# A change to a kernel

A Trainium2 kernel in Tile. Each change is traced through the code before it is run; then its result is given, and at the end why.

## The inputs

From the reference program:

~~~python
D_MODEL = 1024
BATCH = 1
SEQ = 512
DEPTH = 1
CHUNK = 64
BAND_CHUNKS = 9
ATTN_HEADS = 8
HEAD_DIM = 64
ATTN_WIDTH = ATTN_HEADS * HEAD_DIM
POOL_WINDOWS = (2, 4, 8, 16)
POOL_GROUPS = len(POOL_WINDOWS)
POOL_WIDTH = D_MODEL // 2
POOL_GROUP_DIM = POOL_WIDTH // POOL_GROUPS
MAX_REL_DIST = 256
N_REL = 2 * MAX_REL_DIST + 1
D_FF = 2816
CONV_WIDTH = 3
N_BRANCH = 2
IN_WIDTH = 3 * ATTN_WIDTH + POOL_WIDTH + N_BRANCH * D_MODEL
EPS = 1e-6
D_MIX = D_MODEL
D_PLE = 256
DA = D_MIX // 2
HA = 4
DA_V = DA // HA
DA_QK = DA_V // 2
DB = D_MIX - DA
HB = 16
DB_H = DB // HB
D_IN = 3 * DA + 3 * DB
GRID_W = 64
WIN_R = 8
WIN_C = 16
Q_COLS = 16
K_COLS = 32
ROPE_THETA = 10000.0
Q_BLOCK = 128
NEG = -1e30
N_GROUPS = 4
EXPERTS_PER_GROUP = 8
N_EXPERTS = N_GROUPS * EXPERTS_PER_GROUP
TOP_K = 2
D_EXPERT = 512
MOE_BLOCK = 128
_drawn_inputs = setup_inputs
def setup_inputs(seed=0):
    out = dict(first_inputs(seed))
    for name, value in second_inputs(seed + 1).items():
        if name != "x":
            out[name + "_2"] = value
    return out
def setup_inputs(seed=0):
    import zlib
    import numpy as np
    out = dict(_drawn_inputs(seed))
    spreads = {}
    factors = {'b_gate': 7.363,
     'rel_bias': 3.162,
     'conv_b': 3.314,
     'g_mix_2': 3.873,
     'g_qa_2': 4.955,
     'g_ka_2': 4.646,
     'lam_q1_2': 3.019,
     'g_sub_2': 5.012,
     'g_qb_2': 8.0,
     'g_kb_2': 8.0,
     'rpb_2': 5.716,
     'g_ffn_2': 3.219,
     'g_plg_2': 32.985,
     'g_ple_2': 35.725}
    for name, (base, spread) in spreads.items():
        noise = np.random.default_rng([zlib.crc32(name.encode()), seed]).standard_normal(out[name].shape)
        drawn = base * np.exp(spread * noise) if base else spread * noise
        out[name] = __import__('jax').numpy.asarray(drawn.astype(out[name].dtype))
    for name, factor in factors.items():
        out[name] = (out[name] * factor).astype(out[name].dtype)
    return out
~~~

## The kernel

This version passes the check below. Parts that the changes do not touch are left out, as marked.

~~~python
import math
from collections import deque
from contextlib import ExitStack
import numpy as np
import concourse.bacc as bacc
import concourse.bass as bass
import concourse.tile as tile
from concourse import bass_utils, mybir
F32 = mybir.dt.float32
F32R = mybir.dt.float32r
AF = mybir.ActivationFunctionType
OP = mybir.AluOpType
AX = mybir.AxisListType
PSUM = bass.MemoryType.PSUM
P = 128
S = 512
D = 1024
KC = D // P
D_FF = 2816
NF = D_FF // P
NEG = -1e30
EPS = 1e-6
LAM_INIT = 0.8 - 0.6 * math.exp(-0.3 * 0)
N_EXP = 32
SLOTS = 64
RING_A, RING_B, ONCE = 8, 4, 4
# ... lines 27 to 35 stand in the diff
def _tiles(w, order):
    k, n = w.shape
    t = w.reshape(k // P, P, n // P, P)
    ks = np.array([a for a, _ in order])
    ms = np.array([b for _, b in order])
    t = t[ks, :, ms, :]
    t = t.reshape(-1, 8, P, P).transpose(0, 2, 1, 3)
    return np.ascontiguousarray(t.reshape(-1, P, 8 * P))
def _m_major(k, ms):
    return [(kk, m) for m in ms for kk in range(k)]
def _k_major(k, ms):
    return [(kk, m) for kk in range(k) for m in ms]
_COLS = {}
def _col_layout():
    at = 0
# ... lines 51 to 59 left out
def _cst_layout():
    at = 0
    for name, n in (
        ("ident", 128), ("tri", 128), ("iota64", 64), ("invc", 64), ("b64", 8),
# ... lines 64 to 69 left out
def _constants():
    f = np.float32
    c = {}
    c["ident"] = np.eye(P, dtype=f)
# ... lines 74 to 88 left out
def _na_index():
    r, cl, kr, kc = np.meshgrid(np.arange(8), np.arange(16), np.arange(8), np.arange(32), indexing="ij")
    res = []
    for j in (0, 1, 3):
        c = 16 * j + cl
        cs = np.clip(c - 8, 0, 48)
# ... lines 95 to 102 left out
def _layout(inputs):
# ... lines 104 to 108 left out
    pT = a["p_2"][0, 0].T
    L["pT"] = np.ascontiguousarray(pT.reshape(2, P, S).transpose(1, 0, 2))
    def cols(v):
        return v.reshape(-1, P).T
# ... lines 113 to 115 left out
    parts = {
# ... lines 117 to 120 left out
        "gsub": cols(a["g_sub_2"][0]), "gqb": cols(np.tile(a["g_qb_2"][0], 4)), "gkb": cols(np.tile(a["g_kb_2"][0], 4)),
# ... lines 122 to 138 left out
    ao, po = a["w_attn_out"][0], a["w_pool_out"][0]
# ... lines 140 to 142 left out
    at = []
# ... lines 144 to 146 left out
    at = []
# ... lines 148 to 160 left out
def _r(ap):
    return ap.bitcast(F32)
# ... lines 163 to 171 left out
def _drain(gen):
    for _ in gen:
        pass
class Prog:
    def __init__(self, tc, A, ctx, stop=None):
        self.tc, self.nc, self.A, self.ctx, self.stop = tc, tc.nc, A, ctx, stop
        nc = self.nc
        self.cp = ctx.enter_context(tc.tile_pool(name="cp", bufs=1))
        self.base = ExitStack()
        self.ring = self.base.enter_context(tc.tile_pool(name="ring", bufs=4))
        self.hls = [self.base.enter_context(tc.tile_pool(name="hl", bufs=2))]
        self.nk = self.base.enter_context(tc.tile_pool(name="nk", bufs=2))
# ... lines 184 to 197 left out
        self.ident = self.cst("ident")
        self.ones = self.cp.tile([P, P], F32, name="ones")
# ... lines 200 to 207 left out
    def psum(self, mm, at):
        if self.psx is not None:
            self.psx.close()
        self.psx = ExitStack()
        self.n_mm = mm
        self.pd = self.psx.enter_context(self.tc.tile_pool(name=f"pd{mm}", bufs=mm, space=PSUM))
        self.pa = self.psx.enter_context(self.tc.tile_pool(name=f"pa{mm}", bufs=at, space=PSUM))
    def name(self, s):
        self.n += 1
        return f"{s}_{self.n}"
    def ps(self, tag="mm", shape=(P, S)):
        pool = self.pd if tag == "mm" else self.pa
        return pool.tile(list(shape), F32, tag=tag, name=self.name(tag))
    def stream(self, name, fine=0):
        ap = self.A[name]
        raws, halves = {}, {}
        def load(i):
            if i not in raws:
                raws[i] = self.ring.tile([P, 1024], F32, tag="raw", name=self.name("raw"))
                for s in (slice(0, 512), slice(512, 1024)) if i < fine else (slice(0, 1024),):
                    self.nc.sync.dma_start(raws[i][:, s], ap[i][:, s])
            return raws[i]
        def half(i, pin=False):
            if i not in halves:
                halves[i] = self.split_w(load(i), i < fine, pin)
            return halves[i]
# ... lines 234 to 240 left out
        tile_of.load = load
        tile_of.half = half
        return tile_of
    def split_w(self, raw, fine=False, pin=False):
        hl = self.hls[self.nhl // 2 % len(self.hls)]
        self.nhl += 1
        hi = hl.tile([P, 8, P], F32R, tag="wh", name=self.name("wh"))
        lo = hl.tile([P, 8, P], F32R, tag="wl", name=self.name("wl"))
        h2, l2 = hi.rearrange("p a b -> p (a b)"), lo.rearrange("p a b -> p (a b)")
        for s in (slice(0, 512), slice(512, 1024)) if fine else (slice(0, 1024),):
            i = self.nc.scalar.copy(h2[:, s], raw[:, s])
            j = self.nc.vector.tensor_sub(l2[:, s], raw[:, s], _r(h2)[:, s])
            if pin:
# ... lines 254 to 259 stand in the diff
        mm(out, w[0], x[1], start=False, stop=False)
        mm(out, w[1], x[0], start=False, stop=last)
    def dense(self, w, x, jobs, group=1, hooks=None, spare=0):
        jobs, tags = list(jobs), ["mm"] * min(group, self.n_mm) + ["at"] * (max(group - self.n_mm, 0) + spare)
        while jobs:
            now, jobs = jobs[:group], jobs[group:]
            pss = [self.ps(tags.pop(0) if tags else "mm") for _ in now]
            for h, s in enumerate(HALVES if hooks else (FULL,)):
                for k in range(now[0][1]):
                    xk = [t[:, s] for t in x(k)]
                    for (t0, n, _), ps in zip(now, pss):
                        self.mm3(ps[:, s], w(t0 + k), xk, k == 0, k == n - 1)
                        yield 650.0
# ... lines 273 to 275 left out
            for (_, _, put), ps in zip(now, pss):
                put(ps)
    def dense_halves(self, w, x, jobs, hook):
        pss = [self.ps() for _ in jobs]
# ... lines 280 to 286 left out
    def dense_tok(self, w, x, t0, put):
        pv = [self.ps() for _ in range(3)] + [self.ps("at")]
        mm = self.nc.tensor.matmul
        for k in range(KC):
            wr = w.row(t0 + 4 * k, 4)
            for b in range(4):
                xh, xl = (t[:, b * P : (b + 1) * P] for t in x(k))
                mm(pv[b], xh, wr[0], start=k == 0, stop=False)
                mm(pv[b], xl, wr[0], start=False, stop=False)
                mm(pv[b], xh, wr[1], start=False, stop=k == KC - 1)
                yield 650.0
        for b in range(4):
            put(b, pv[b])
    def dense_pairs(self, w, x, t0, put, tags, hooks=(None, None)):
        mm = self.nc.tensor.matmul
        for h in range(2):
            pv = [self.ps(t) for t in tags[h]]
            for k in range(KC):
                wr = w.row(t0 + 4 * k, 4)
                for i, ps in enumerate(pv):
                    xh, xl = (t[:, (2 * h + i) * P : (2 * h + i + 1) * P] for t in x(k))
# ... lines 308 to 314 left out
    def split(self, src, hi, lo, scale=None):
# ... lines 316 to 322 left out
    def scaled(self, at, name, c, n=1):
# ... lines 324 to 326 left out
    def ssq(self, pool=None, acc=None):
        nc, pool = self.nc, pool or self.nk
        if acc is None:
            acc = pool.tile([P, S], F32, tag="sqacc", name=self.name("sqacc"), bufs=1)
        last = {}
        def add(chunk, c, s=FULL):
# ... lines 333 to 342 left out
            ps = self.ps("at")[:, : s.stop - s.start]
# ... lines 344 to 347 left out
    def ssq_cols(self, by_token):
        nc, sums, sqs = self.nc, {}, []
        def add(chunk, c, s):
            if c == 0:
                sums[s.start] = self.ps("at")
            n = s.stop - s.start
            if c % 2 == 0:
                sqs.append(self.nk.tile([P, S], F32, tag="sq", name=self.name("sq"), bufs=3))
# ... lines 356 to 366 left out
            ps = self.ps("at")
# ... lines 368 to 374 left out
    def rstd(self, out, ps, n, pool=None, exact=False, tmp=None, unit=1.0, pin=False, behind=False):
# ... lines 376 to 382 left out
        nc.scalar.activation(out, out, AF.Exp, scale=-0.5)
# ... lines 384 to 391 left out
    def bridge(self, h, src, g, resid, xh, xl, gname, add=None, between={}):
# ... lines 393 to 420 left out
        ps = self.ps("at")
# ... lines 422 to 424 left out
    def block1(self):
        tc, nc, A = self.tc, self.nc, self.A
        self.hlx, ctx, first = ExitStack(), ExitStack(), ExitStack()
        self.hls.append(self.hlx.enter_context(tc.tile_pool(name="hl2", bufs=2, side="right")))
        mid = first.enter_context(tc.tile_pool(name="mid1", bufs=4, side="right"))
        big = ctx.enter_context(tc.tile_pool(name="big1", bufs=3))
        wk = first.enter_context(tc.tile_pool(name="wk1", bufs=2))
# ... lines 432 to 435 left out
        def A_(tag, n, name):
            return wk.tile([P, n], F32, tag=tag, name=name, bufs=2)
        w = self.stream("w_in", 1)
        xh, xl = bigt("xh"), bigt("xl")
        xc = []
        warm = self.ps("at")
# ... lines 442 to 453 left out
        add, done = self.ssq()
# ... lines 455 to 468 left out
        _drain(self.dense(w, x, [(m * 8, KC, put_qk(m)) for m in range(8)], group=3))
        _drain(self.dense_tok(w, x, 64, lambda b, ps: nc.scalar.activation(v[:, b], ps, AF.Copy, scale=r1t[:, b : b + 1])))
# ... lines 471 to 488 left out
                sc = self.ps("at")
# ... lines 490 to 502 left out
        def attention():
            both, prs = [], {0: scores(0)}
            yield 4000.0
            for h in range(8):
# ... lines 507 to 509 left out
                pr, pTs = prs.pop(h), []
                for kb in range(4):
                    pt = self.ps("at")
# ... lines 513 to 515 left out
                    pT = A_(f"p{kb}", n, f"pT{h}_{kb}")
# ... lines 517 to 520 left out
                if h % 2:
                    po = self.ps("at")
# ... lines 523 to 530 left out
        hb = wk.tile([P, 16], F32, tag="hb", name="hb", bufs=1)
# ... lines 532 to 534 left out
        def put_u(g):
            def put(ps):
                W = POOL_W[g]
                up = wk.tile([P, 16 + S], F32, tag="up", name=f"up{g}")
# ... lines 539 to 541 left out
                while sh < W:
                    nxt = wk.tile([P, 16 + S], F32, tag="win", name=f"win{g}_{sh}")
# ... lines 544 to 559 left out
        def side():
# ... lines 561 to 565 left out
        _drain(fill)
        self.log_exp_set()
        ph, pl = midt("ph", F32R), midt("pl", F32R)
# ... lines 569 to 572 left out
            ps = self.ps("at")
# ... lines 574 to 586 left out
        for m in range(KC):
            for j, (hi, lo) in enumerate(((oh, ol), (ph, pl))):
                _drain(self.dense(w, lambda k: (hi[:, k], lo[:, k]), [(m * 8 + j * 4, 4, put_y(m, j))]))
# ... lines 590 to 593 left out
        add, done = self.ssq()
# ... lines 595 to 603 left out
        _drain(self.dense(w, y, jobs[:5], group=3))
# ... lines 605 to 611 left out
        self.xhl = lambda i: (xp.tile([P, KC, S], F32R, tag="xh", name=f"xh{i}"), xp.tile([P, KC, S], F32R, tag="xl", name=f"xl{i}"))
# ... lines 613 to 615 left out
    def ffn(self):
        tc, nc, A = self.tc, self.nc, self.A
        ctx = ExitStack()
        act = ctx.enter_context(tc.tile_pool(name="act2", bufs=12))
        wk = ctx.enter_context(tc.tile_pool(name="wk2", bufs=2))
        xh, xl = self.xhl(1)
        add, done = self.ssq_cols(False)
# ... lines 623 to 662 left out
        def put_f(half, m):
            def put(ps, s=FULL):
                if half == 0:
                    nc.scalar.copy(f[:, m], ps)
# ... lines 667 to 670 left out
        for half in range(2):
            jobs = [(m * 16 + j * 8, KC, put_up(m, j)) for m in range(half * 11, half * 11 + 11) for j in range(2)]
            for n, _ in enumerate(self.dense(wu, lambda k: (xh[:, k], xl[:, k]), jobs, group=3, hooks=None if half else hooks, spare=0 if half else 2)):
# ... lines 674 to 679 left out
            if not half:
                _drain(self.dense(wd, a, jobs, group=3))
        _drain(self.dense(wd, a, jobs[:6], group=3))
        self.gp = self.scaled(8, "nffnpost", -0.5 / D, 8)
        rp = self.rp = self.nk.tile([P, S], F32, tag="r", name="rfp")
        self.dense_halves(wd, a, jobs[6:], lambda: self.rstd(rp[:, HALVES[0]], donef(HALVES[0]), D))
        self.rstd(rp[:, HALVES[1]], donef(HALVES[1]), D)
        ctx.close()
    def ple(self, T, gp):
        nc = self.nc
        t = self.mp.tile([P, 4, D], F32, name="plew", tag="hnh")
        w, pT = t[:, 0:2].rearrange("p a (b c) -> p (a b) c", c=P), t[:, 2].rearrange("p (b s) -> p b s", s=S)
        nc.sync.dma_start(pT, self.A["pT"])
        for i in range(2):
            nc.sync.dma_start(t[:, i], self.A["w_ple"][i])
        yield
        self.pn = []
        sums = self.rple = T("rple", tag="xs", bufs=1, pool=gp)
        for m in range(KC):
            if m % 4 == 0:
# ... lines 700 to 706 stand in the diff
            else:
                sq = T(f"plq{m}")
                nc.scalar.activation(sq, ps, AF.Square)
# ... lines 710 to 716 stand in the diff
        tc, nc, A = self.tc, self.nc, self.A
        left, right, work, first = ExitStack(), ExitStack(), ExitStack(), ExitStack()
        pv = left.enter_context(tc.tile_pool(name="pv3", bufs=1))
        mid = left.enter_context(tc.tile_pool(name="mid3", bufs=2))
        op = work.enter_context(tc.tile_pool(name="op3", bufs=1))
        wk = work.enter_context(tc.tile_pool(name="wk3", bufs=2))
        xh, xl = self.xhl(2)
        add, done = self.ssq_cols(True)
        w = self.stream("w_in2")
        bridge = lambda h, between={}: self.bridge(h, self.f, self.gp, self.xT, xh, xl, "gmix", None, between)
        w.half(0)
        bridge(0, {0: lambda: w.half(1, True), 2: lambda: w.half(2, True)})
        oh, ol = ({1: op.tile([P, 4, S], F32R, name=n + "1")} for n in ("oh", "ol"))
        def midt(n, dt=F32):
            return mid.tile([P, 4, S], dt, tag="mid", name=n)
        def T(n, name, dt=F32):
            return hp[0].tile([P, n], dt, tag="t", name=name, bufs=5)
        def H(tag, name, bufs=2):
            return hp[0].tile([P, S], F32, tag=tag, name=name, bufs=bufs)
        def one(name, n=1, bufs=1):
            return wk.tile([P, n], F32, tag=name.split("_")[0], name=name, bufs=bufs)
        ropeg = wk.tile([P, 384], F32, tag="rope", name="rope", bufs=1)
# ... lines 739 to 742 left out
        c2 = -0.5 / D
        gqb = self.scaled(25, "gqb", 32.0 ** -0.5 * -0.5 / 32)
        gkb = self.scaled(26, "gkb", -0.5 / 32)
        turn = {}
        for i in range(2):
            g = ropeg[:, 256 + 64 * i : 320 + 64 * i]
            t = wk.tile([P, 2, 4, 64], F32, tag=f"turn{i}", name=f"turn{i}", bufs=1)
            for o in range(2):
                for f, c in ((0, 1.0), (1, 1.0 if o else -1.0)):
                    nc.vector.scalar_tensor_tensor(
                        t[:, f, :, 32 * o : 32 * o + 32], rope[:, f], c * (-0.5 if i else 0.5 * 64.0**-0.5) / 64,
                        g[:, 32 * (o ^ f) : 32 * (o ^ f) + 32].unsqueeze(1).to_broadcast([P, 4, 32]), OP.mult, OP.mult,
                    )
            turn[i] = t
        sums, r2t, ebs = one("sums", 4), one("r2t", 4), {n: one(f"eb{n}", 4) for n in (32, 64)}
# ... lines 758 to 763 left out
        def after0():
# ... lines 765 to 767 left out
            hp.append(first.enter_context(tc.tile_pool(name="hp3", bufs=2, side="right")))
# ... lines 769 to 773 left out
        waiting = deque()
        def heads(name, n, finish, tables=None):
            k = S // n
            v = lambda t: t.rearrange("p (h d) -> p h d", d=n)
            def put(h, pss):
# ... lines 779 to 791 left out
                for i, ps in enumerate(pss):
                    y = H("hy", f"y{name}{h}{i}", 3)
                    nc.vector.tensor_mul(v(y), v(ps), q[:, i * k : (i + 1) * k].unsqueeze(2).to_broadcast([P, k, n]))
                    if tables is not None:
                        cs, sn = (tables[:, f, 2 * h + i].unsqueeze(1).to_broadcast([P, k, n]) for f in range(2))
# ... lines 797 to 801 left out
                    waiting.append((finish, 2 * h + i, y))
            return put
        def turned(finish, b, y):
            pt = self.ps("at")
# ... lines 806 to 842 left out
        _drain(project([
# ... lines 844 to 856 left out
        def n_scores(c, j):
# ... lines 858 to 868 left out
            for hp in range(2):
                s = T(512, f"s{c}{j}{hp}")
                z = one(f"zb_{c}{j}{hp}", 2, 4)
                sc = self.ps("at")
                for e in range(2):
                    hh = hp * 2 + e
                    hs = slice(32 * hh, 32 * hh + 32)
                    cs = slice(256 * e, 256 * e + 256)
# ... lines 877 to 883 left out
                for e in range(2):
                    cs = slice(256 * e, 256 * e + 256)
# ... lines 886 to 888 left out
        def n_transposes(c, j, ss):
            pT = []
            for half in range(2):
                pt = self.ps("at")
# ... lines 893 to 899 left out
        def n_values(c, j, pT):
            po = self.ps("at")
# ... lines 902 to 931 left out
        _drain(fill)
# ... lines 933 to 939 left out
        def T(n, name, dt=F32):
            return dp.tile([P, n], dt, tag="t", name=name)
# ... lines 942 to 952 left out
                sc = self.ps("at")
# ... lines 954 to 964 left out
            pt = self.ps("at")
# ... lines 966 to 987 left out
            pt = self.ps("at")
# ... lines 989 to 992 left out
        def differential():
# ... lines 994 to 1001 left out
            for n in range(16):
                h, i = n // 4, n % 4
                if i == 0:
                    heads[h] = self.ps("at"), one(f"ds_{h}", 4, 2), one(f"dss_{h}", 4, 2)
# ... lines 1006 to 1011 left out
                if i == 3 and norms:
                    _drain(norms.popleft())
# ... lines 1014 to 1016 left out
            _drain(norms.popleft())
# ... lines 1018 to 1025 left out
        _drain(fill)
# ... lines 1027 to 1036 left out
        _drain(out_part(0, 4, put_x))
        left.close()
        self.base.close()
    def first_max(self, pool, out, vals, mx, n, iota, name):
# ... lines 1041 to 1044 left out
        first = pool.tile([P, 4], F32, tag="fm", name=name + "f", bufs=4)
        nc.vector.tensor_reduce(first, c, AX.X, OP.min)
        nc.vector.tensor_tensor(out, c, first.unsqueeze(2).to_broadcast([P, 4, n]), OP.is_equal)
    def open_moe(self):
        tc, nc = self.tc, self.nc
        self.moex = ExitStack()
        mp = self.mp = self.moex.enter_context(tc.tile_pool(name="mp", bufs=1, side="right"))
        self.ringa = self.moex.enter_context(tc.tile_pool(name="ringa", bufs=RING_A, side="right"))
        self.wkx = ExitStack()
        self.wk = self.wkx.enter_context(tc.tile_pool(name="wk4", bufs=1, side="right"))
        self.wrt = self.wk.tile([P, KC, 36], F32, name="wrt")
        nc.gpsimd.dma_start(self.wrt.rearrange("p a b -> p (a b)"), self.A["w_rt"])
        self.loaded, self.experts = 0, {}
        self.hnh = mp.tile([P, 4, D], F32R, name="hnh", tag="hnh")
        self.hnl = mp.tile([P, 4, D], F32R, name="hnl", tag="hnl")
        self.load_pieces(RING_A)
        self.lg = self.ps("at")
        self.sqx = self.wk.tile([P, 2, S], F32, name="sqx")
        self.late, self.lows = [], []
# ... lines 1064 to 1067 left out
        return pool.tile(shape, dt, tag="raw", name=name)
    def load_pieces(self, upto):
        while self.loaded < min(upto, 6 * N_EXP):
            i, self.loaded = self.loaded, self.loaded + 1
            e, n, h = ORDER[i]
            k = 2 if n == "w2_2" else 4
            shape, name = [P, k, 2048 // k], f"{n}_{e}_{h}"
            if i < len(FIRST):
                t = getattr(self, FIRST[i]).tile(shape, F32, tag="raw", name=name)
            else:
                t = self.piece(shape, name)
            self.nc.sync.dma_start(t, self.A[n][e].rearrange("(p h k) n -> h p k n", p=P, k=k)[h])
            self.experts.setdefault(e, {}).setdefault(n, []).append(t)
    def tokens(self, m):
        nc, wk = self.nc, self.wk
# ... lines 1083 to 1098 left out
        def rows():
            pt = self.ps("at")
# ... lines 1101 to 1111 left out
        self.late = [logits, rows]
    def route(self, st):
        tc, nc, A = self.tc, self.nc, self.A
        mp, wk = self.mp, self.wk
        posm = mp.tile([P, 4, N_EXP], F32, name="posm")
        wt = mp.tile([P, 4, N_EXP, 2], F32, name="wt")
# ... lines 1118 to 1120 left out
        def t4(name, n=0):
            return wk.tile([P, 4, n] if n else [P, 4], F32, name=name)
# ... lines 1123 to 1127 left out
        logits, rows = self.late
# ... lines 1129 to 1156 left out
            pp = self.ps("at")
# ... lines 1158 to 1165 left out
        pq = self.ps("at")
# ... lines 1167 to 1188 left out
        nc.vector.tensor_mul(q4(wt[:, :, :, 0]), bg(w8), ogb)
        pc = self.ps("at")
        for a in range(4):
            nc.tensor.matmul(pc[:, :N_EXP], one16, s16[:, a], start=a == 0, stop=a == 3)
        nc.vector.tensor_copy(cnt, pc[:, :N_EXP])
        nc.vector.tensor_reduce(cmax, pc[:, :N_EXP], AX.X, OP.max)
        yield
    def moe(self):
# ... lines 1197 to 1199 left out
        self.ringb = rb.enter_context(tc.tile_pool(name="ringb", bufs=RING_B))
        self.slots = deque([self.ringa] * RING_A + [self.ringb] * RING_B)
        gp = rb.enter_context(tc.tile_pool(name="gp5", bufs=2))
        once = ExitStack()
        self.once = once.enter_context(tc.tile_pool(name="once", bufs=ONCE))
        self.load_pieces(len(FIRST))
        routing = self.route(st)
        next(routing)
        hnh, hnl = self.hnh, self.hnl
        posm, wt, cnt, cmax = st
        HG = 4
        n = HG * SLOTS
        GS, XS = {}, {}
        def onehot(hg, each=None):
            e0 = hg * HG
            GS[hg] = []
            for b in range(4):
                if b and each is not None:
                    next(each)
                g = gp.tile([P, n], F32R, name=f"G{hg}{b}", tag="G", bufs=8)
                nc.vector.tensor_tensor(
                    g.rearrange("p (e s) -> p e s", e=HG), self.cst("iota64").unsqueeze(1).to_broadcast([P, HG, SLOTS]),
                    posm[:, b, e0 : e0 + HG].unsqueeze(2).to_broadcast([P, HG, SLOTS]), OP.is_equal,
                )
                GS[hg].append(g)
        def gather(hg):
            if hg not in GS:
                onehot(hg)
# ... lines 1228 to 1247 stand in the diff
        wk = ctx.enter_context(tc.tile_pool(name="wk5", bufs=2, side="right"))
# ... lines 1249 to 1299 stand in the diff
                nc.scalar.copy(ys, py[other])
# ... lines 1301 to 1315 stand in the diff
                ns = slice(nn * S, nn * S + S)
                self.split(y[:, ns], Yh[:, ns], Yl[:, ns])
# ... lines 1318 to 1325 stand in the diff
            cf = late[0].tile([P, N_EXP], F32, tag="cf", name="cf", bufs=1)
            need = late[0].tile([P, N_EXP, 8], mybir.dt.int32, tag="need", name="need", bufs=1)
            nc.vector.tensor_copy(cf, cnt)
            nc.vector.tensor_tensor(
                need, cf.unsqueeze(2).to_broadcast([P, N_EXP, 8]),
                self.cst("b64").unsqueeze(1).to_broadcast([P, N_EXP, 8]), OP.is_gt,
            )
            need = need.rearrange("p e b -> p (e b)")
            most = nc.values_load(cmax[0:1, 0:1], min_val=0, max_val=S)
            with tc.If(most > SLOTS):
                with tc.For_i(0, N_EXP, 1) as e:
                    with tc.For_i(1, 8, 1) as b:
# ... lines 1338 to 1340 left out
        def spill_block(e, b):
            one = bass.ds(e, 1)
            pc = late[0].tile([P, 4], F32, tag="pc", name="pc", bufs=1)
            wc = late[0].tile([P, 4, 2], F32, tag="wc", name="wc", bufs=1)
# ... lines 1345 to 1347 left out
            nc.vector.tensor_copy(wc.unsqueeze(2), wt[:, :, one])
            g = T("Gs", n=4 * SLOTS, dt=F32R, tag="Gs", bufs=1)
            v = lambda t: t.rearrange("p (b s) -> p b s", b=4)
            nc.vector.tensor_tensor(
                v(g), self.cst("iota64").unsqueeze(1).to_broadcast([P, 4, SLOTS]),
                pc.unsqueeze(2).to_broadcast([P, 4, SLOTS]), OP.is_equal,
            )
            xs = T("xss", n=D, tag="Y", bufs=2)[:, :S]
            ps = self.ps("at")
            for f in range(KC):
                fs, cs = slice(f * P, (f + 1) * P), slice(f * SLOTS, (f + 1) * SLOTS)
                for q in range(4):
                    nc.tensor.matmul(ps[:, cs], hnh[:, q, fs], v(g)[:, q], start=q == 0, stop=False)
                    nc.tensor.matmul(ps[:, cs], hnl[:, q, fs], v(g)[:, q], start=False, stop=q == 3)
            nc.scalar.copy(xs, ps)
            po = self.ps("at")
            for q in range(4):
                nc.tensor.transpose(po[:SLOTS, q * P : (q + 1) * P], v(_r(g))[:, q], self.ident)
            OT = T("OTs", dt=F32R, tag="OT", bufs=2)
            nc.vector.tensor_copy(OT[:SLOTS], po[:SLOTS])
            ps = self.ps("at")
            for q in range(4):
                nc.tensor.matmul(ps[:SLOTS, :2], v(_r(g))[:, q], wc[:, q], start=q == 0, stop=q == 3)
            rs = T("rss", p=SLOTS, n=2, tag="rs", bufs=3)
            nc.vector.tensor_copy(rs, ps[:SLOTS, :2])
            hs = []
            for n_ in ("w1_2", "w3_2"):
                src = A[n_][one].rearrange("o (p k) n -> k p (o n)", p=P)
                ph = self.ps()
                for k in range(KC):
                    w = T(f"{n_}s{k}")
                    nc.gpsimd.dma_start(w, src[k])
                    nc.tensor.matmul(ph[:SLOTS], xs[:, k * SLOTS : (k + 1) * SLOTS], w, start=k == 0, stop=k == KC - 1)
                hs.append(ph)
            h = T("hs")
            nc.scalar.activation(h[:SLOTS], hs[0][:SLOTS], AF.Silu, scale=rs[:, 1:2])
            nc.vector.scalar_tensor_tensor(h[:SLOTS], hs[1][:SLOTS], rs[:, 0:1], h[:SLOTS], OP.mult, OP.mult)
# ... lines 1385 to 1391 stand in the diff
            src = A["w2_2"][one].rearrange("o (p k) n -> k p (o n)", p=P)
            for nn in range(2):
                ns = slice(nn * S, nn * S + S)
                py = self.ps()
                for k in range(4):
                    w = T(f"w2s{nn}{k}")
                    nc.gpsimd.dma_start(w, src[k][:, ns])
                    nc.tensor.matmul(py[:SLOTS], hT[:, k * SLOTS : (k + 1) * SLOTS], w, start=k == 0, stop=k == 3)
                self.split(py[:SLOTS], Yh[:SLOTS, ns], Yl[:SLOTS, ns])
            for f in range(KC):
                ps = self.ps("at")
                yh, yl = (y.rearrange("q (p f) -> q f p", f=KC)[:SLOTS, f] for y in (Yh, Yl))
# ... lines 1404 to 1464 stand in the diff
            nc.sync.dma_start(raws[i], A["w_plg"][2 * i : 2 * i + 2].rearrange("i p n -> p i n"))
        def half(i, pin=False):
            if i not in halves:
                t = halves[i] = self.piece([P, 2, D], f"plgs{i}", F32R)
                raw = raws[i // 2][:, i % 2]
                hi, lo = nc.scalar.copy(t[:, 0], raw), nc.vector.tensor_sub(t[:, 1], raw, _r(t[:, 0]))
                if pin:
                    self.tc.keep_in_program_order(hi)
                    self.tc.keep_in_program_order(lo)
            return halves[i]
        def w(t):
            v = half(t // 8)
            return v[:, 0, t % 8 * P : (t % 8 + 1) * P], v[:, 1, t % 8 * P : (t % 8 + 1) * P]
        raw(0)
# ... lines 1479 to 1488 stand in the diff
            sqs[c] = acc if c == 0 else T(f"tsq{c}")
            nc.scalar.activation(sqs[c], self.xT[:, c], AF.Square)
            if 1 < c:
                nc.vector.tensor_add(acc, acc, sqs[c - 1])
        for c, _ in enumerate(last[0]):
            self.split(self.xT[:, c], xh[:, c], xl[:, c], scale=self.par("gplg", c))
            if c < 2:
                half(c + 1)
            else:
                square(c - 2)
        square(KC - 2)
        square(KC - 1)
        before = sqs[KC - 1]
        raw(2)
        raw(3)
        def norm():
            ps = self.ps("at")
            nc.tensor.matmul(ps, self.ones, acc, start=True, stop=False)
            nc.tensor.matmul(ps, self.ones, before, start=False, stop=True)
            self.log_exp_set()
            self.rstd(r, ps, D, None, tmp=T("tn"))
            self.scaled(16, "gple", self.rstd(rp, self.rple, D, None, tmp=T("tp"), behind=True), 8)
        cr = -0.5 / D
        def put(m):
            def put_(ps, s=FULL):
                t = T(f"sg{m}")
                pt = pn[m // 4][:, m % 4]
                if s.start == 0:
                    nc.vector.scalar_tensor_tensor(pt, pt, self.gs[:, 16 + m : 17 + m], rp, OP.mult, OP.mult)
                nc.vector.scalar_tensor_tensor(t[:, s], ps[:, s], cr, r[:, s], OP.mult, OP.mult)
                nc.scalar.activation(t[:, s], t[:, s], AF.Sigmoid)
                nc.vector.tensor_mul(t[:, s], t[:, s], pt[:, s])
# ... lines 1521 to 1523 left out
        x = lambda k: (xh[:, k], xl[:, k])
        jobs = [(m * 8, KC, put(m)) for m in range(KC - 1)]
        for i, _ in enumerate(self.dense(w, x, jobs, group=3)):
# ... lines 1527 to 1564 left out
~~~

## The check

Each version is built for the chip and then run in the instruction-level simulator with its race detector on. The run must end, and the outputs must be finite and agree with the reference within bounds. A version can fail by a data race, a semaphore race, a deadlock, NaN or inf, wrong values, a read of memory that it has not written, or a refusal by the build. The simulator fills memory that was never written with NaN and refuses most reads of bytes that still belong to an earlier tile. Tile gives a tile its slot at its first write; tiles of one tag take their slots in the order in which the code first writes them, while other ready work may be reordered; a deadlock over slots is found when the kernel is built.

## Change 1, to the kernel above

~~~diff
--- before.py
+++ after.py
@@ -27,9 +27,9 @@
 FIRST = ["ringa"] * RING_A + ["once"] * ONCE + ["ringb"] * RING_B
 _up = lambda e: [(e, n, h) for n in ("w1_2", "w3_2") for h in range(2)]
 _down = lambda e: [(e, "w2_2", h) for h in range(2)]
-ORDER = _up(0) + _down(0) + _up(2)[:2] + _up(1) + _up(2)[2:] + _down(1)
-for _e in range(3, N_EXP + 1):
-    ORDER += (_up(_e) if _e < N_EXP else []) + _down(_e - 1)
+ORDER = _up(0) + _down(0) + _down(1) + _up(1) + _up(2) + _up(3)
+for _e in range(2, N_EXP, 2):
+    ORDER += _down(_e) + _down(_e + 1) + (_up(_e + 2) + _up(_e + 3) if _e + 2 < N_EXP else [])
 POOL_W = (2, 4, 8, 16)
 FULL = slice(0, S)
 HALVES = (slice(0, S // 2), slice(S // 2, S))
@@ -254,6 +254,10 @@
                 self.tc.keep_in_program_order(i)
                 self.tc.keep_in_program_order(j)
         return hi, lo
+    def mm(self, *args, **kw):
+        return self.tc.keep_in_program_order(self.nc.tensor.matmul(*args, **kw))
+    def tr(self, *args, **kw):
+        return self.tc.keep_in_program_order(self.nc.tensor.transpose(*args, **kw))
     def mm3(self, out, w, x, first, last):
         mm = self.nc.tensor.matmul
         mm(out, w[0], x[0], start=first, stop=False)
@@ -700,7 +704,7 @@
                 self.pn.append(self.piece([P, 4, S], f"pn{m // 4}", keep=True))
             ps = self.ps()
             for k in range(2):
-                nc.tensor.matmul(ps, w[:, 2 * m + k], pT[:, k], start=k == 0, stop=k == 1)
+                self.mm(ps, w[:, 2 * m + k], pT[:, k], start=k == 0, stop=k == 1)
             nc.scalar.copy(self.pn[m // 4][:, m % 4], ps)
             if m == 0:
                 nc.scalar.activation(sums, ps, AF.Square)
@@ -710,7 +714,7 @@
                 nc.vector.tensor_add(sums, sums, sq)
             yield
         ps = self.ps()
-        nc.tensor.matmul(ps, self.ones, sums, start=True, stop=True)
+        self.mm(ps, self.ones, sums, start=True, stop=True)
         nc.scalar.copy(sums, ps)
         yield
     def block2(self):
@@ -1228,20 +1232,21 @@
             G = GS[hg]
             xs = XS[hg] = (late[0] if hg % 2 else gp).tile([P, KC, n], F32, tag="xs", name=f"xs{hg}", bufs=1)
             for f2 in range(KC // 2):
-                ps = self.ps("at")
+                ps = self.ps()
                 for q in range(2):
                     f = 2 * f2 + q
                     for b in range(4):
                         fs = slice(f * P, (f + 1) * P)
-                        nc.tensor.matmul(ps[:, q * n : (q + 1) * n], hnh[:, b, fs], G[b], start=b == 0, stop=False)
-                        nc.tensor.matmul(ps[:, q * n : (q + 1) * n], hnl[:, b, fs], G[b], start=False, stop=b == 3)
-                nc.scalar.copy(xs[:, 2 * f2 : 2 * f2 + 2].rearrange("p a b -> p (a b)"), ps)
-                yield 1750.0
+                        self.mm(ps[:, q * n : (q + 1) * n], hnh[:, b, fs], G[b], start=b == 0, stop=False)
+                        self.mm(ps[:, q * n : (q + 1) * n], hnl[:, b, fs], G[b], start=False, stop=b == 3)
+                    if q:
+                        nc.scalar.copy(xs[:, 2 * f2 : 2 * f2 + 2].rearrange("p a b -> p (a b)"), ps)
+                    yield
         late = []
         onehot(0, routing)
         first = gather(0)
-        next(first)
-        next(first)
+        for _ in range(4):
+            next(first)
         _drain(routing)
         self.wkx.close()
         ctx = ExitStack()
@@ -1249,51 +1254,64 @@
         def T(name, p=P, n=S, dt=F32, tag="t", bufs=3, pool=None):
             pool = pool or (wk if tag in ("t", "h", "rs") else late[0])
             return pool.tile([p, n], dt, tag=tag, name=name, bufs=bufs)
-        def factors(out, g, e):
+        wt4 = T("wt4", n=4 * N_EXP * 4, dt=F32R, tag="wt4", bufs=1, pool=wk).rearrange("p (b e c l) -> p b e c l", b=4, c=2, l=2)
+        wf = wt.rearrange("p b e c -> p (b e c)")
+        wh, wl = (wt4[:, :, :, :, i].rearrange("p b e c -> p (b e c)") for i in range(2))
+        nc.vector.tensor_copy(wh, wf)
+        nc.vector.tensor_sub(wl, wf, _r(wh))
+        RS, HS, Y, OTS = {}, {}, {}, {}
+        cols = lambda pr: slice(pr % 2 * P, pr % 2 * P + P)
+        halves = lambda q: (slice(64 * q, 64 * q + 64), slice(64 - 64 * q, 128 - 64 * q))
+        def factors(pr):
+            ps = self.ps("at")
             for b in range(4):
-                nc.tensor.matmul(out, _r(g[b]), wt[:, b, e].rearrange("p e c -> p (e c)"), start=b == 0, stop=b == 3)
+                w = wt4[:, b, 2 * pr : 2 * pr + 2].rearrange("p e c l -> p (e c l)")
+                self.mm(ps[:, :8], GS[2 * pr // HG][b][:, cols(pr)], w, start=b == 0, stop=b == 3)
+            rs = RS[pr] = T(f"rs{pr}", n=2, tag="rs", bufs=3)
+            for q in range(2):
+                mine, _ = halves(q)
+                nc.vector.tensor_reduce(rs[mine], ps[mine, 4 * q : 4 * q + 4].rearrange("p (c l) -> p c l", l=2), AX.X, OP.add)
         def up(e):
             W, xs, el = self.experts[e], XS[e // HG], e % HG
-            hs = []
+            pr, q = e // 2, e % 2
+            mine, other = halves(q)
+            if q == 0:
+                HS[pr] = T(f"h{pr}", tag="h", bufs=1)
+            h = HS[pr]
             for n_ in ("w1_2", "w3_2"):
-                if hs:
-                    ps = self.ps("at")
-                    factors(ps[:SLOTS, :2], [g[:, el * SLOTS : (el + 1) * SLOTS] for g in GS[e // HG]], slice(e, e + 1))
-                    rs = T(f"rs{e}", p=SLOTS, n=2, tag="rs", bufs=3)
-                    nc.vector.tensor_copy(rs, ps[:SLOTS, :2])
                 ph = self.ps()
                 for k in range(KC):
                     rows = slice(64 * (k % 2), 64 * (k % 2) + 64)
-                    nc.tensor.matmul(
+                    self.mm(
                         ph[rows], xs[:, k, el * SLOTS : (el + 1) * SLOTS], W[n_][k // 4][:, k % 4], start=k < 2, stop=k >= KC - 2
                     )
-                t = T(f"hb{e}{n_}", p=64)
-                nc.scalar.copy(t, ph[64:128])
-                a = T(f"ha{e}{n_}", p=64, tag="t" if hs else "h", bufs=3 if hs else 2)
-                nc.vector.tensor_add(a, t, ph[0:64])
-                hs.append(a)
-            nc.scalar.activation(hs[0], hs[0], AF.Silu, scale=rs[:, 1:2])
-            nc.vector.scalar_tensor_tensor(hs[0], hs[1], rs[:, 0:1], hs[0], OP.mult, OP.mult)
-            return hs[0]
-        Y = {}
-        def down(e, h):
-            W, q = self.experts[e], e % 2
+                t = T(f"hb{e}{n_}")
+                nc.scalar.copy(t[mine], ph[other])
+                a = T(f"ha{e}{n_}") if n_ == "w3_2" else h
+                nc.vector.tensor_add(a[mine], t[mine], ph[mine])
+                if e == 0 and n_ == "w1_2":
+                    factors(0)
+            rs = RS[pr]
+            nc.scalar.activation(h[mine], h[mine], AF.Silu, scale=rs[mine, 1:2])
+            nc.vector.scalar_tensor_tensor(h[mine], a[mine], rs[mine, 0:1], h[mine], OP.mult, OP.mult)
+        def turn(pr):
+            pt, h = self.ps("at"), HS.pop(pr)
+            for k in range(4):
+                self.tr(pt[:, k * P : (k + 1) * P], h.rearrange("q (p k) -> q k p", k=4)[:, k], self.ident)
+            hT = HS[pr, "T"] = T(f"hT{pr}", tag="hT", bufs=1)
+            nc.scalar.copy(hT, pt)
+        def down(e):
+            W, pr, q = self.experts[e], e // 2, e % 2
             if q == 0:
-                Y[e // 2] = T(f"Y{e}", n=D, tag="Y", bufs=2)
-            y = Y[e // 2]
-            pt = self.ps("at")
-            for k in range(4):
-                nc.tensor.transpose(pt[:, k * SLOTS : (k + 1) * SLOTS], h.rearrange("q (p k) -> q k p", k=4)[:, k], self.ident[:64, :64])
-            hT = T(f"hT{e}", n=4 * SLOTS, tag="hT", bufs=2)
-            nc.vector.tensor_copy(hT, pt[:, : 4 * SLOTS])
-            yield
-            mine, other = slice(64 * q, 64 * q + 64), slice(64 - 64 * q, 128 - 64 * q)
+                Y[pr] = T(f"Y{pr}", n=D, tag="Y", bufs=2)
+            y, hT = Y[pr], HS[pr, "T"]
+            mine, other = halves(q)
             for nn in range(2):
                 py = self.ps()
                 for k in range(4):
                     rows = slice(64 * (k % 2), 64 * (k % 2) + 64)
-                    nc.tensor.matmul(
-                        py[rows], hT[:, k * SLOTS : (k + 1) * SLOTS], W["w2_2"][k // 2][:, k % 2, nn * S : (nn + 1) * S],
+                    self.mm(
+                        py[rows], hT[:, k * P + 64 * q : k * P + 64 * q + 64], W["w2_2"][k // 2][:, k % 2, nn * S : (nn + 1) * S],
                         start=k < 2, stop=k >= 2,
                     )
                 ys = y[mine, nn * S : (nn + 1) * S]
@@ -1301,15 +1319,13 @@
                 nc.vector.tensor_add(ys, ys, py[mine])
         def back(pr):
             g = GS[2 * pr // HG]
-            cs = slice((pr % 2) * P, (pr % 2) * P + P)
             po = self.ps("at")
             for b in range(4):
-                nc.tensor.transpose(po[:, b * P : (b + 1) * P], _r(g[b])[:, cs], self.ident)
-            OT = T(f"OT{pr}", dt=F32R, tag="OT", bufs=2)
-            nc.vector.tensor_copy(OT, po)
-            return OT
-        def combine(pr, OT):
-            y = Y.pop(pr)
+                self.tr(po[:, b * P : (b + 1) * P], _r(g[b])[:, cols(pr)], self.ident)
+            OTS[pr] = T(f"OT{pr}", dt=F32R, tag="OT", bufs=2)
+            nc.scalar.copy(OTS[pr], po)
+        def combine(pr):
+            y, OT = Y.pop(pr), OTS.pop(pr)
             Yh = T(f"Yh{pr}", n=D, dt=F32R, tag="Yh", bufs=1)
             Yl = T(f"Yl{pr}", n=D, dt=F32R, tag="Yl", bufs=1)
             for nn in range(2):
@@ -1318,8 +1334,8 @@
             yield
             for f in range(KC):
                 ps = self.ps("at")
-                nc.tensor.matmul(ps, Yh.rearrange("q (p f) -> q f p", f=KC)[:, f], OT, start=True, stop=False)
-                nc.tensor.matmul(ps, Yl.rearrange("q (p f) -> q f p", f=KC)[:, f], OT, start=False, stop=True)
+                self.mm(ps, Yh.rearrange("q (p f) -> q f p", f=KC)[:, f], OT, start=True, stop=False)
+                self.mm(ps, Yl.rearrange("q (p f) -> q f p", f=KC)[:, f], OT, start=False, stop=True)
                 nc.vector.tensor_add(self.xT[:, f], self.xT[:, f], ps)
                 yield
         def spill():
@@ -1385,7 +1401,7 @@
             pt = self.ps("at")
             for k in range(4):
                 nc.tensor.transpose(pt[:, k * SLOTS : (k + 1) * SLOTS], h[:SLOTS].rearrange("q (p k) -> q k p", k=4)[:, k], self.ident[:SLOTS, :SLOTS])
-            hT = T("hTs", n=4 * SLOTS, tag="hT", bufs=2)
+            hT = T("hTs", n=4 * SLOTS, tag="hT", bufs=1)
             nc.vector.tensor_copy(hT, pt[:, : 4 * SLOTS])
             Yh = T("Yhs", n=D, dt=F32R, tag="Yh", bufs=1)
             Yl = T("Yls", n=D, dt=F32R, tag="Yl", bufs=1)
@@ -1404,61 +1420,60 @@
                 nc.tensor.matmul(ps, yh, OT[:SLOTS], start=True, stop=False)
                 nc.tensor.matmul(ps, yl, OT[:SLOTS], start=False, stop=True)
                 nc.vector.tensor_add(self.xT[:, f], self.xT[:, f], ps)
+        def some(gen, n):
+            for _ in range(n):
+                if next(gen, "end") == "end":
+                    return
         _drain(first)
-        nxt, last = iter(()), [None]
+        self.psum(5, 3)
+        last = [None]
         tail = self.tail(last, T, gp)
-        h, pend, ots = None, None, {}
         side = self.ple(T, gp)
-        SIDE = {25: 1, 27: 2, 28: 3, 29: 3, 31: 1}
-        for e in range(N_EXP + 1):
-            if e < N_EXP:
-                self.load_pieces(6 * e + len(FIRST) - (0 if e < 2 else ONCE))
-                if e == 2:
-                    nxt = gather(1)
-                elif e and e % HG == 0 and e + HG < N_EXP:
-                    nxt = gather(e // HG + 1)
-                h2 = up(e)
-                if e == 2:
-                    self.psum(5, 3)
-                if e == 1:
-                    once.close()
-                    late.append(ctx.enter_context(tc.tile_pool(name="wk6", bufs=1)))
-                if e in (2, 24, 25):
-                    next(nxt)
-                if e != 1:
-                    next(nxt, None)
-                if e == 3:
-                    next(nxt)
-                for _ in range(SIDE.get(e, 0)):
-                    next(side)
-                if e == N_EXP - 1:
-                    next(tail)
-            if e:
-                d = down(e - 1, h)
-                next(d)
-                if pend is not None:
-                    _drain(pend)
-                    pend = None
-                if e % 2 and e > 1:
-                    ots = back((e - 1) // 2)
-                if e == N_EXP:
-                    next(tail)
-                _drain(d)
-                if e == 1:
-                    ots = back(0)
-                if (e - 1) % 2:
-                    pend = last[0] = combine((e - 1) // 2, ots)
-                    next(pend)
-            if e == HG - 1:
+        used = [0]
+        def load(n):
+            used[0] += n
+            self.load_pieces(len(FIRST) + used[0] - (2 if used[0] > 6 * N_EXP - 4 * 6 else 0))
+        up(0)
+        load(4)
+        up(1)
+        once.close()
+        late.append(ctx.enter_context(tc.tile_pool(name="wk6", bufs=1)))
+        nxt, pend = iter(()), iter(())
+        for pr in range(N_EXP // 2):
+            if pr % 2 == 0 and (pr // 2 + 1) * HG < N_EXP:
+                nxt = gather(pr // 2 + 1)
+            more = nxt if pr < N_EXP // 2 - 2 else side
+            for i in range(4):
+                some(pend, 2)
+                some(more, 0 if i % 2 and pr == N_EXP // 2 - 1 else 1)
+                if i == (1 if pr else 2):
+                    turn(pr)
+            back(pr)
+            if 2 * pr + 2 < N_EXP:
+                factors(pr + 1)
+            if pr == N_EXP // 2 - 1:
+                next(tail)
+            for e in (2 * pr, 2 * pr + 1):
+                down(e)
+                load(2)
+            if pr == 1:
                 spill()
-            h = h2
+            pend = combine(pr)
+            next(pend)
+            if pr % 2 == 1 and (pr // 2 + 2) * HG < N_EXP:
+                onehot(pr // 2 + 2)
+            for e in (2 * pr + 2, 2 * pr + 3):
+                if e < N_EXP:
+                    up(e)
+                    load(4)
+        last[0] = pend
+        some(side, 6)
+        next(tail)
         _drain(tail)
         ctx.close()
         rb.close()
     def tail(self, last, T, gp):
         nc, A = self.nc, self.A
-        xh = self.mp.tile([P, 4, D], F32R, name="txh", tag="hnh").rearrange("p a (b s) -> p (a b) s", s=S)
-        xl = self.mp.tile([P, 4, D], F32R, name="txl", tag="hnl").rearrange("p a (b s) -> p (a b) s", s=S)
         raws, halves = {}, {}
         def raw(i):
             raws[i] = self.piece([P, 2, D], f"plg{i}")
@@ -1479,10 +1494,12 @@
         raw(1)
         yield
         pn = self.pn
+        xh = self.mp.tile([P, 4, D], F32R, name="txh", tag="hnh").rearrange("p a (b s) -> p (a b) s", s=S)
+        xl = self.mp.tile([P, 4, D], F32R, name="txl", tag="hnl").rearrange("p a (b s) -> p (a b) s", s=S)
         yield
         half(0, True)
-        acc = T("tacc", tag="h", bufs=2)
-        r = T("tr", tag="h", bufs=2)
+        acc = T("tacc", tag="Y", bufs=2)
+        r = T("tr", tag="Y", bufs=2)
         rp = T("rp", tag="OT", bufs=2)
         sqs = {}
         def square(c):
~~~

### Trace

1. Hunks in order.
- `ORDER`: expert piece order in `ringa`, `once`, `ringb`.
- `mm`/`tr`: PE instructions kept in program order.
- `ple`: its matmuls go through `mm`.
- `gather`: PSUM tag "mm", eight yields instead of four; `next(first)` four times.
- `wt4`: new F32R tile [128,512], tag "wt4" in `wk`.
- `factors`: per pair, F32R, tag "rs" now 128 partitions.
- `up`: halves of one `h` (tag "h", bufs 1).
- `turn`, `down`: pair transpose, `hT` [128,512], bufs 1.
- `back`, `combine`: `OTS` dict, ACT copy.
- Spill `hTs`: bufs 1.
- Main loop rewritten by pairs; `psum(5, 3)` moved before `up(0)`.
- `tail`: `txh`/`txl` created later; `tacc`, `tr` on tag "Y".

2. Piece order. `_up` gives 4, `_down` 2. Indices: up0 0-3, down0 4-5, down1 6-7, up1 8-11, up2 12-15, up3 16-19. The loop gives 15·4 + 14·8 = 172, total 192 = 6·32. `FIRST` puts 0-7 in `ringa`, 8-11 (up1) in `once`, 12-15 (up2) in `ringb`. `once.close()` follows `up(1)`, the only user of `once`. Correct.

3. Does a load need a slot whose reader comes later? After `up(0)`, `load(4)` reaches 20: pieces 16-19 over up0. After down(0): 20,21 over 4,5; after down(1): 22,23 over 6,7. After up(2): 24-27 in `ringb`; after up(3): 28-31 over 16-19. In steady state piece i replaces i-12. At pr=13, used goes 162, 164, 168, 172; loaded reaches 184, then 186 through the `- 2`. Pieces 184,185 replace 172,173 (up29), already read.

4. Last trips. At pr=14 `ple` takes `pn0` in place of 174 (up29). The take/keep code is left out; assuming a kept slot leaves the rotation, 186,187 replace 175 and 176 (down28, just issued), 188,189 replace 177,178, and 190,191 replace 179 and 180 (up30, just issued). `pn1` at pr=15 replaces 181, and raw(0), raw(1) replace 182,183. `half(0)` follows over 184 (up31). No load precedes the last reader of its slot. Every `self.experts` entry exists at use: up(5) uses 28-31, loaded after up(3). No deadlock here.

5. `gather`. In one PSUM bank, the q=0 group ends (`stop=b == 3`) before q=1 begins with start. The Trainium skill's PSUM page says a start clears written bits, not data, so q=0's sums stand. Interleaved work between yields uses other banks. Eight yields, four `some(more, 1)` a trip: gather(1) finishes at pr=1's fourth call, before up(4). gather(7) runs in pr 12-13, before up(28). The last yield follows the last copy, so nothing is left untraced.

6. G tiles, bufs 8. GS[0] and GS[1] fill the tag. `onehot(2)` comes at the end of pr=1, after `back(1)`, GS[0]'s last reader. `factors(2)` at pr=1 reads GS[1], made at pr=0; `factors(4)` at pr=3 reads GS[2]. onehot(7) at pr=11 follows `back(11)` on GS[5]. XS: gather(2) at pr=2 reuses `gp` after up(3); gather(3) at pr=4 follows up(7). Both closed.

7. `wt4`: 4·32·2·2 = 512. `wt4[..., i]` has strides 128, 4, 2, which merge to step 2, count 256, matching `wf`. Both halves are written as F32R by DVE before `factors(0)`. The matmul gives [128, 8]: rows are pair slots, columns (e,c,l). `ps[mine, 4 * q : 4 * q + 4]` selects the expert's own columns and reduces l: hi+lo, fp32 out. G is exactly 0/1, so the values agree to rounding. `rs[mine, 1:2]` starts at partition 0 or 64, with `h[mine]`.

8. `up`: `nc.scalar.copy(t[mine], ph[other])` crosses halves as Y's copy does; `tensor_add(a[mine], t[mine], ph[mine])` has one PSUM input. Is `h` wholly written before `turn`? up(2pr) writes 0:64 and up(2pr+1) 64:128, both before `turn(pr)`, so the full 128-row transpose reads no unwritten byte. The new `h` at up(2pr+2) follows `turn(pr)`. Tag "t" has three slots: hb, hb, ha.

9. `turn`: column k·128+slot of `hT` holds hidden rows p·4+k. `down` takes `k * P + 64 * q`, 64 wide, against `W["w2_2"][k // 2][:, k % 2]`, row p·4+k. This matches. `hT` is last read by down(2pr+1), before the next turn.

10. `combine`: the first `next` splits Y; four `some(pend, 2)` give the eight f steps, complete before `back(pr+1)`. OT and Y at two slots suffice. At `spill()` (pr=1) OTS[1] and Y[1] are live, with one slot free each for OTs and xss; `hTs` finds hT[1] already read. rs: RS[2] plus `rss`, three slots. `hnh` is still intact.

11. PSUM: 5+3 = 8 banks. "at" tiles are each consumed before their user ends, and `first` is drained before `psum(5, 3)`. `up(0)` then runs under the new pools. Kept program order on PE follows slot order, so no wait points forward.

12. Ends. `ple`: 10 yields; calls 4+2+6 cover it. `plew` on "hnh" comes at pr=14 after gather(7). `rple` on tag "xs" in `gp` follows XS[6]'s last read by up(27) at pr=12. `txh` is first written after `plew`'s last matmul. `tail` iterates `last[0]` with eight remaining steps, splitting xT[:, c] after step c. `tacc` and `tr` use the two Y slots: Y14 and Y15 are already split.

13. Space: wk loses one "h" buffer (2 KiB) and gains `wt4` (2 KiB); hT goes from 2·1 KiB to 1·2 KiB. No net growth apart from padding.

14. Weighing: the riskiest new accesses are the strided F32R views of `wt4`, closed by mergeable strides, and the ring slots at the end, closed by `load` following each `down` and `up`. What remains uncertain is the left-out `piece` code and how `keep_in_program_order` behaves on PE. No printed line leads to a failure, so the forecast is a pass.

Verdict before the run: it passes the check (chance of passing: 80 in 100).

### Result

The version passed the check. It also gave the right result on a Trainium2 chip.

## Why change 1 passed

A near version deadlocked:

~~~text
DeadlockException: Deadlock detected!
Tile G30_10131 (needed by I-10132, InstTensorTensor from kernel.py::1224) is waiting for a slot of tag 'G' of pool 'gp5' (bufs=8); all of that tag's slots are held by G10_9131, G11_9133, G12_9135, G13_9137, G20_9445, G21_9447, G22_9449, G23_9451.
Tile Yhs_9729 (needed by I-9542, BassTileConditionalBlock from kernel.py::1351) is waiting for a slot of tag 'Yh' of pool 'wk6' (bufs=1); all of that tag's slots are held by Yh1_9439.
[cut]
~~~

From that version to this one:

~~~diff
--- before.py
+++ after.py
@@ -1457,4 +1457,6 @@
                 down(e)
                 load(2)
+            if pr == 1:
+                spill()
             pend = combine(pr)
             next(pend)
@@ -1465,6 +1467,4 @@
                     up(e)
                     load(4)
-            if pr == 1:
-                spill()
         last[0] = pend
         some(side, 6)
@@ -1475,6 +1475,4 @@
     def tail(self, last, T, gp):
         nc, A = self.nc, self.A
-        xh = self.mp.tile([P, 4, D], F32R, name="txh", tag="hnh").rearrange("p a (b s) -> p (a b) s", s=S)
-        xl = self.mp.tile([P, 4, D], F32R, name="txl", tag="hnl").rearrange("p a (b s) -> p (a b) s", s=S)
         raws, halves = {}, {}
         def raw(i):
@@ -1497,4 +1495,6 @@
         yield
         pn = self.pn
+        xh = self.mp.tile([P, 4, D], F32R, name="txh", tag="hnh").rearrange("p a (b s) -> p (a b) s", s=S)
+        xl = self.mp.tile([P, 4, D], F32R, name="txl", tag="hnl").rearrange("p a (b s) -> p (a b) s", s=S)
         yield
         half(0, True)
~~~

The tightest place is `spill()` against tag "Yh", which has `bufs=1` and is shared by `Yh{pr}` in `combine` and `Yhs` in the spill block. In the passing version `spill()` stands after both `down(e)` calls of pr=1 and before `pend = combine(pr)`. By then the four `some(pend, 2)` calls of that trip have issued all eight output steps of `combine(0)`, so Yh0 has no reader left to issue and `Yhs` can take its slot.

In the near version `spill()` stood at the end of the trip. `next(pend)` had already written Yh1, but its eight output steps were only issued in pr=2, after the conditional block. The block waits for Yh1 to be released, and Yh1's readers come behind the block. The message names this wait: `Yhs_9729` needs the slot "held by Yh1_9439".

The G30 line is likely a consequence: the G1 tiles are read last by `back(3)`, behind the stuck block, and `onehot(3)` needs their slots. The message is cut, so the full cycle is not shown.

The deciding rule comes from the code and the message: with one slot, every reader of the holder must be able to come before the next tile's first write. The build stopped the near version, so it never reached a chip. This version ran correctly on one.

The trace in hindsight. The forecast was right. Step 10 came closest to the deciding fact: "four `some(pend, 2)` give the eight f steps, complete before `back(pr+1)`" shows Yh0 finished before `spill()` at pr=1. But its slot list for the spill names `OTs`, `xss`, `hTs` and `rss` and leaves out `Yhs` and `Yls`, on the one-slot tags "Yh" and "Yl"; the printed message names the wait on "Yh". Step 4 assumed that the kept `pn` slots leave the rotation, in left-out code. Step 11's "so no wait points forward" and step 14's doubt about `keep_in_program_order` rested on unseen behaviour. The pass settles that neither stops this build or gives wrong results.

To carry over. When a reordered loop leaves a generator half issued across a conditional block, list every one-slot tag that the block writes and check that all readers of its present holder are issued before the block.
